# A change to a kernel

A Trainium2 kernel in raw Bass. Each change is traced through the code before it is run; then its result is given, and at the end why.

## The inputs

From the reference program:

~~~python
D_MODEL = 1024
BATCH = 1
SEQ = 256
DEPTH = 2
GRID_W = 64
CTX_LEN = 256
EPS = 1e-6
F_FLOOR = 1e-20
N_MOD = 6
HG_WIDTH = 512
HG_HEADS = 4
HG_DIM = HG_WIDTH // HG_HEADS
CHUNK = 16
SC_WIDTH = 512
SC_HALF = SC_WIDTH // 2
CONV_W = 3
IN_COLS = 5 * HG_WIDTH + 3 * SC_WIDTH
SPLITS = tuple(HG_WIDTH * i for i in range(1, 6)) + (5 * HG_WIDTH + SC_WIDTH, 5 * HG_WIDTH + 2 * SC_WIDTH)
PEER_HEADS = 8
PEER_QDIM = 256
PEER_HALF = PEER_QDIM // 2
N_KEYS = 128
N_EXPERTS = N_KEYS * N_KEYS
PEER_TOPK = 16
PEER_BLOCK = 128
DEPTH_2 = 4
N_MIXERS = 3
N_META = 16
NORM_EPS = 1e-6
FOX_HEADS = 16
FOX_HEAD_DIM = D_MODEL // FOX_HEADS
FOX_Q_BLOCK = 128
FOX_IN = 4 * D_MODEL + FOX_HEADS
GLA_HEADS = 4
GLA_DK = D_MODEL // 2 // GLA_HEADS
GLA_DV = D_MODEL // GLA_HEADS
GLA_GATE_RANK = 16
GLA_GATE_NORMALIZER = 16.0
GLA_CHUNK = 64
GLA_QK = GLA_HEADS * GLA_DK
GLA_V = GLA_HEADS * GLA_DV
GLA_IN = 2 * GLA_QK + 2 * GLA_V + GLA_GATE_RANK
GDN_HEADS = 8
GDN_DK = 128
GDN_DV = 128
def setup_inputs(seed=0):
    out = dict(first_inputs(seed))
    for name, value in second_inputs(seed + 1).items():
        if name != "x":
            out[name + "_2"] = value
    return out
def setup_inputs(seed=0):
    import zlib
    import numpy as np
    out = dict(_drawn_inputs(seed))
    spreads = {}
    factors = {'ctx': 2.673,
     'c_ctx': 3.692,
     'fox_q_gain_2': 8.0,
     'fox_k_gain_2': 8.0,
     'gla_o_gain_2': 4.93,
     'gdn_o_gain_2': 7.38}
    for name, (base, spread) in spreads.items():
        noise = np.random.default_rng([zlib.crc32(name.encode()), seed]).standard_normal(out[name].shape)
        drawn = base * np.exp(spread * noise) if base else spread * noise
        out[name] = __import__('jax').numpy.asarray(drawn.astype(out[name].dtype))
    for name, factor in factors.items():
        out[name] = (out[name] * factor).astype(out[name].dtype)
    return out
~~~

## The kernel

This version passes the check below. Parts that the changes do not touch are left out, as marked.

~~~python
import numpy as np
from collections import namedtuple
from contextlib import ExitStack, contextmanager
from itertools import chain
import concourse.bass as bass
from concourse import mybir
from concourse.alu_op_type import AluOpType as ALU
F32 = mybir.dt.float32
F32R = mybir.dt.float32r
I32 = mybir.dt.int32
U32 = mybir.dt.uint32
ACT = mybir.ActivationFunctionType
AX = mybir.AxisListType.X
P = 128
D = 1024
KD = D // P
EPS = 1e-6
SEQ = 256
TWO = 2 * SEQ
DEPTH = 2
HG_HEADS = 4
# ... lines 22 to 28 left out
T2 = META + SEQ
# ... lines 30 to 33 left out
D_FF = 2816
KF = D_FF // P
# ... lines 36 to 87 left out
class Program:
    def __init__(self, nc):
        self.nc, self.stages, self.used, self.done, self.signals = nc, 0, 0, 0, []
@contextmanager
def stage(k, name, signals, carried=(), pool_computes=False):
    k.stages += 1
    sems = [k.nc.alloc_semaphore(f"{name}_{s}_{k.stages}") for s in signals.split()]
    settle(k, 2)
    k.signals.append(sems + list(carried))
    with k.nc.Block(no_gpsimd_drain=not pool_computes) as block:
        yield block, namedtuple("Signals", signals)(*sems)
def settle(k, kept):
    old = k.signals.pop(0) if len(k.signals) >= kept else []
# ... lines 101 to 104 left out
def sbuf(k, es, name, shape, dtype=F32):
    k.stages += 1
    return es.enter_context(k.nc.sbuf_tensor(f"{name}_{k.stages}", shape, dtype))
# ... lines 108 to 119 left out
def plan_weights(a):
    units = []
    def chunks(w, order):
        for c in order:
            units.append((w[c], w.shape[-1]))
    for l in range(DEPTH):
        chunks(a.w_in[l], (*range(4, 12), *range(4), *range(12, 32)))
# ... lines 127 to 129 left out
        chunks(a.w_out[l], range(8))
        chunks(a.peer_wq[l], range(16))
    for i in range(4):
# ... lines 133 to 135 left out
        chunks(extra[j], range(extra.shape[1]))
        chunks(w_in[j], range(w_in.shape[1]))
        chunks(w_out[j], range(8))
        gate_up = a.w_gate_up_2[i]
        for c in range(KF):
            chunks(gate_up, (c, KF + c))
        for c in range(KD):
            for k0 in range(0, KF, KD):
                n = min(KD, KF - k0) * P
# ... lines 145 to 150 left out
class Norm:
    signals = "squares added sum logged root scaled shifted"
    def __init__(self, k, x, T, gain, shift, out, scaled=False):
        self.k, self.x, self.T, self.gain, self.shift, self.out, self.scaled = k, x, T, gain, shift, out, scaled
    def place(self, es):
        k, T = self.k, self.T
        self.sq = self.out
        self.total = sbuf(k, es, "total", [P, T])
        self.rstd = self.total
        self.bank = k.bank[BANKS - 1][:, 0:T]
    def done(self, s):
        return s.scaled if self.shift is None else s.shifted
# ... lines 163 to 172 left out
    def act_shift(self, act, s, c):
        if self.shift is not None:
# ... lines 175 to 183 left out
    def dve_add(self, dve, s):
        for c in range(1, KD):
# ... lines 186 to 188 left out
            dve.tensor_tensor(self.total[:, :], self.sq[:, 0, :] if c == 1 else self.total[:, :], self.sq[:, c, :],
                              ALU.add).then_inc(s.added, 1)
    def dve_scale(self, dve, s, c):
        if c == 0:
            dve.wait_ge(s.root, 1)
        if self.shift is not None:
            last = dve.tensor_tensor(self.out[:, c, :], self.x[:, c, :], self.rstd[:, :], ALU.mult)
        else:
            for t0, n, g in self.gain(c):
                last = dve.scalar_tensor_tensor(out=self.out[:, c, t0:t0 + n], in0=self.x[:, c, t0:t0 + n], scalar=g,
                                                in1=self.rstd[:, t0:t0 + n], op0=ALU.mult, op1=ALU.mult)
        last.then_inc(s.scaled, 1)
def rms_norm(k, name, x, T, gain, out, sp_side):
    norm = Norm(k, x, T, gain, None, out)
    with ExitStack() as es, stage(k, name, norm.signals + " loaded") as (block, s):
        norm.place(es)
        @block.sync
        def _(sp):
            sp_side(sp, s)
        @block.scalar
        def _(act):
            norm.act_squares(act, s)
            norm.act_root(act, s)
        @block.tensor
        def _(pe):
            norm.pe_sum(pe, s)
        @block.vector
        def _(dve):
            norm.dve_add(dve, s)
            for c in range(KD):
                norm.dve_scale(dve, s, c)
LAG = 4
SIDE_BANKS = (BANKS - 2, BANKS - 1)
class Steps:
    def __init__(self, program):
        self.program = program
        self.need = next(program, None)
    def run(self, evicted, most=2):
        for _ in range(most):
            if self.need is not None and self.need <= evicted:
                self.need = next(self.program, None)
    def finish(self):
        while self.need is not None:
            self.need = next(self.program, None)
def nothing(eng, s):
    return iter(())
def open_weights(k, es):
    k.w_high, k.w_low = (sbuf(k, es, n, [P, SPLIT, D], F32R) for n in ("w_high", "w_low"))
    k.fresh = k.made = k.used
# ... lines 238 to 244 stand in the diff
    made_from, k.made = k.made, min(len(k.units), k.used + (SPLIT - 1 if ahead else 0))
    made_to = k.made
# ... lines 247 to 252 stand in the diff
        unit_of += [(c, j) for j in range(o[0])]
        last_unit.append(len(unit_of) - 1)
    evictions, gone, evicted = [], 0, []
    for u in range(n_units):
        here = []
        while gone < len(outs) and last_unit[gone] <= u and len(here) < 2 and (gain is None or u >= LAG):
            here.append(gone)
            gone += 1
        evictions.append(here)
        evicted.append(gone)
    evictions[-1] += range(gone, len(outs))
    before = lambda u: evicted[u - 1] if u > 0 else 0
    def width(u):
        return k.units[u][1]
    with ExitStack() as es, stage(k, name, "x_high x_low took squares added sum logged root scaled shifted " + signals,
                                  pool_computes=pool_computes) as (block, s):
        if split_x is None:
            high, low = (sbuf(k, es, n, [P, KT, T], F32R) for n in ("x_high", "x_low"))
        else:
            high, low = split_x
        if gain is not None:
            sq = k.H[:, :, 0:T]
            total = sbuf(k, es, "total", [P, T])
            total_bank = k.bank[SIDE_BANKS[1]][:, 0:T]
        rooted = norm is not None and not norm.scaled
        together = 3 if norm is not None else 1
        if rooted:
            norm.place(es)
        @block.sync
        def _(sp):
            if sp_side is not None:
                sp_side(sp, s)
            for u in range(made_from, made_to - ring_kept):
                sp.wait_ge(k.low_made, count(u))
                load_unit(k, sp, u + RING)
            if sp_end is not None:
                sp_end(sp, s)
        if pool_side is not None:
            @block.gpsimd
            def _(pool):
                pool_side(pool, s)
        @block.tensor
        def _(pe):
            steps = None
            if rooted:
                fill(k, pe, 16, 0)
                norm.pe_sum(pe, s)
                fill(k, pe, 14, 0)
            elif norm is not None:
                fill(k, pe, 10, 0)
            elif split_x is None:
                fill(k, pe, 4, 0)
            for u, (c, j) in enumerate(unit_of):
                n, m, t0, nt = outs[c]
                if j == 0 and c >= outs_banks:
                    pe.wait_ge(s.took, c - outs_banks + 1)
                pe.wait_ge(k.low_made, count(first + u))
                slot = (first + u) % SPLIT
                if 0 < u < together:
                    continue
                if u == 0 and together > 1:
                    for v in range(1, together):
                        pe.wait_ge(k.low_made, count(first + v))
                    for t in range(KD):
                        pe.wait_ge(s.x_low, t + 1)
                        ends = []
                        for v in range(together):
                            slot = (first + v) % SPLIT
                            for n_pass, (w, xx) in enumerate(((k.w_high, high), (k.w_high, low), (k.w_low, high))):
                                last = pe.matmul(k.bank[v][0:m, 0:nt], w[:, slot, t * m:(t + 1) * m], xx[:, t, t0:t0 + nt],
                                                 start=(t == 0 and n_pass == 0), stop=(t == KD - 1 and n_pass == 2))
                            ends.append(last)
# ... lines 325 to 338 stand in the diff
                    pe.matmul(total_bank, k.ones, total[:, :], start=True, stop=True).then_inc(s.sum, 1)
                if u == lag:
                    if gain is not None or rooted:
                        pe.wait_ge(s.logged, 1)
                    steps = Steps(pe_side(pe, s))
                if u > lag:
                    steps.run(before(u))
            if steps is not None:
                steps.finish()
            pe.wait_ge(s.took, len(outs) - 2)
            fill(k, pe, tail, (len(outs) - 3) % outs_banks)
        @block.scalar
        def _(act):
            made = made_from
            def make(end):
                nonlocal made
                while made < min(made_to, end):
                    act.wait_ge(k.landed[made % RING], 16 * (made // RING + 1))
                    if made - SPLIT >= fresh:
                        act.wait_ge(k.unit_done, count(made - SPLIT))
                    act.copy(k.w_high[:, made % SPLIT, 0:width(made)], k.ring[:, made % RING, 0:width(made)]).then_inc(k.high_made, 1)
                    made += 1
            if rooted:
                norm.act_squares(act, s)
            make(first + together)
            if rooted:
                norm.act_root(act, s)
            if split_x is None:
                for t in range(KT):
                    if norm is not None:
                        norm.act_shift(act, s, t)
                        act.wait_ge(norm.done(s), t + 1)
                    if gain is None:
                        act.copy(high[:, t, :], x[:, t, :]).then_inc(s.x_high, 1)
                    else:
                        act.mul(high[:, t, :], x[:, t, :], gain[:, t:t + 1]).then_inc(s.x_high, 1)
            make(first + SPLIT)
            if gain is not None:
                for c in range(KD):
                    act.activation(sq[:, c, :], x[:, c, :], ACT.Square).then_inc(s.squares, 1)
            steps = Steps(act_side(act, s))
            for u in range(n_units):
                make(first + u + SPLIT)
                if gain is not None and u == 2:
                    act.wait_ge(s.sum, 1)
# ... lines 384 to 388 left out
            if tables:
                load_tables(act)
        @block.vector
        def _(dve):
            made = made_from
            def make(end):
                nonlocal made
                while made < min(made_to, end):
                    dve.wait_ge(k.high_made, count(made))
                    n = width(made)
                    dve.tensor_tensor(k.w_low[:, made % SPLIT, 0:n], k.ring[:, made % RING, 0:n],
                                      k.w_high[:, made % SPLIT, 0:n].bitcast(F32), ALU.subtract).then_inc(k.low_made, 1)
# ... lines 401 to 406 left out
            if split_x is None:
                for t in range(KT):
                    if rooted and t + 1 < KT:
                        norm.dve_scale(dve, s, t + 1)
                    dve.wait_ge(s.x_high, t + 1)
                    if gain is None:
                        dve.tensor_tensor(low[:, t, :], x[:, t, :], high[:, t, :].bitcast(F32), ALU.subtract).then_inc(s.x_low, 1)
                    else:
                        dve.scalar_tensor_tensor(out=low[:, t, :], in0=x[:, t, :], scalar=gain[:, t:t + 1], in1=high[:, t, :].bitcast(F32),
                                                 op0=ALU.mult, op1=ALU.subtract).then_inc(s.x_low, 1)
            make(first + SPLIT)
            if gain is not None:
                for c in range(1, KD):
# ... lines 420 to 422 left out
                    dve.tensor_tensor(total[:, :], sq[:, 0, :] if c == 1 else total[:, :], sq[:, c, :], ALU.add).then_inc(s.added, 1)
            steps = Steps(dve_side(dve, s))
            for u in range(n_units):
                make(first + u + SPLIT)
                for c in evictions[u]:
                    dve.wait_ge(k.unit_done, count(first + last_unit[c]))
                    if gain is None:
                        evict(dve, c, k.bank[c % outs_banks], s).then_inc(s.took, 1)
                    else:
                        if c == 0:
                            dve.wait_ge(s.root, 1)
                        evict(dve, c, k.bank[c % outs_banks], s, total).then_inc(s.took, 1)
                steps.run(before(u), dve_steps)
            steps.finish()
def copy(k, eng, out, in_):
    if eng is k.nc.scalar:
        return eng.copy(out, in_)
    return eng.tensor_copy(out, in_)
def transpose_chunks(k, name, jobs):
    groups = [jobs[i:i + 4] for i in range(0, len(jobs), 4)]
    with stage(k, name, "turned act_took dve_took") as (block, s):
        @block.tensor
        def _(pe):
            for g, group in enumerate(groups):
                if g >= BANKS:
                    pe.wait_ge((s.act_took, s.dve_took)[g % 2], (g - BANKS) // 2 + 1)
                for i, (out, in_) in enumerate(group):
                    m, n = in_.shape
                    last = pe.transpose(k.bank[g % BANKS][0:n, i * P:i * P + m], in_, k.ident[0:m, 0:m])
                last.then_inc(s.turned, 1)
        def take(eng, mine, took):
            for g, group in enumerate(groups):
                if g % 2 == mine:
                    eng.wait_ge(s.turned, g + 1)
                    for i, (out, in_) in enumerate(group):
                        m, n = in_.shape
# ... lines 459 to 468 left out
def opening(k, a, norm):
    n_groups = MOD_FIRST // 4
    slots = " ".join(f"landed{n}" for n in range(MOD_FIRST))
    with ExitStack() as es, stage(k, "open", slots + " small const tables tokens cleared done took turned biased multiplied order exps subs folded "
                                  + norm.signals) as (block, s):
# ... lines 474 to 483 left out
        def _(sp):
# ... lines 485 to 491 left out
            for dst, src in ((k.both[:, :, :], a.both), (k.fox_b[:, :], a.fox_b), (k.gdn_ab[:, :], a.gdn_ab)):
                sp.dma_start(dst, src).then_inc(s.tables, 16)
# ... lines 494 to 497 left out
            sp.wait_ge(s.tables, 16 * 3)
# ... lines 499 to 539 left out
        def _(dve):
            order = Order(dve, s.order)
            lb = k.small("lb_logits").rearrange("p (l n) -> p l n", l=DEPTH)
            def take(g):
                dve.wait_ge(s.turned, g + 1)
                bias = k.small("b_mod")[:, 4 * g:4 * g + 4].unsqueeze(2).broadcast_to([P, 4, 2])
                dve.tensor_tensor(k.mods[:, 0, 4 * g:4 * g + 4, :], k.bank[4 + g % 2][:, 0:8].rearrange("p (c q) -> p c q", q=2),
                                  bias, ALU.add).then_inc(s.biased, 1)
# ... lines 548 to 556 left out
            order(dve.tensor_tensor(total[:, :], e[:, 0, :], e[:, 1, :], ALU.add))
# ... lines 558 to 560 left out
            order(dve.tensor_tensor(total[:, :], e[:, 0, :], e[:, 1, :], ALU.add))
            order(dve.tensor_tensor(k.lower[:, 0, :], e[:, 0, :], e[:, 0, :], ALU.subtract))
            order(dve.tensor_tensor(k.lower[:, 1, :], total[:, :], e[:, 0, :], ALU.subtract))
            order(dve.tensor_scalar(k.upper[:, :, :], k.lower[:, :, :], -1.0, 1.0, ALU.mult, ALU.add))
            dve.wait_ge(s.const, 16)
            dve.tensor_reduce(k.fold[:, :], k.ident.rearrange("p (four c) -> p c four", four=4), AX, ALU.add).then_inc(s.folded, 1)
# ... lines 567 to 573 left out
def gain_of(k, dve, l, n):
    scale0, name = ((8, "norm1_g"), (32, "norm2_g"))[n]
    gain = k.small(name)[:, l * KD:(l + 1) * KD].unsqueeze(2).broadcast_to([P, KD, 2])
    dve.scalar_tensor_tensor(out=k.gain[:, l, n, :, :], in0=k.mods[:, l, scale0:scale0 + KD, :], scalar=1.0, in1=gain, op0=ALU.add, op1=ALU.mult)
class Modulation:
    bank = (BANKS - 2, BANKS - 1)
# ... lines 580 to 607 left out
        bank = k.bank[self.bank[half]]
# ... lines 609 to 632 left out
    def dve_bias(self, dve):
# ... lines 634 to 638 left out
        for half, own, m in ((0, 0, MOD_FIRST), (1, self.half - 1, DEPTH * 48 - 1)):
            dve.tensor_tensor(mods[:, m, :], self.turned(half)[:, 0, own, :], bias[:, m:m + 1].broadcast_to([P, 2]), ALU.add)
# ... lines 641 to 643 left out
            last = dve.tensor_tensor(part, self.turned(half)[:, :, o0:o0 + self.half - 1, :], by, ALU.add)
# ... lines 645 to 652 left out
class HgrnSide:
    signals = "turned side_took sig gated fed logs order summed"
    def __init__(self, k, l, values, z, sums, low, gate):
        self.k, self.l, self.values, self.z, self.sums, self.low, self.gate = k, l, values, z, sums, low, gate
# ... lines 657 to 666 left out
    def act(self, act, s):
        k, l, z, sums, low = self.k, self.l, self.z, self.sums, self.low
        def gates(n):
# ... lines 670 to 674 left out
            act.activation(sums[:, n, :], sums[:, n, :], ACT.Identity, scale=upper, bias=lower).then_inc(s.gated, 1)
            act.mul(z[:, n, :], z[:, n, :], upper)
        def logs(n):
            act.wait_ge(s.fed, n + 1)
            act.activation(low[:, n, :], low[:, n, :], ACT.Ln, scale=2.0 ** 60)
# ... lines 680 to 708 left out
    def dve(self, dve, s):
        k, sums, low = self.k, self.sums, self.low
# ... lines 711 to 713 left out
        def feed(n):
            dve.wait_ge(s.gated, n + 1)
            dve.tensor_scalar(low[:, n, :], sums[:, n, :], 1e-20, 2.0 ** -60, ALU.max, ALU.min)
            dve.tensor_scalar(sums[:, n, :], sums[:, n, :], 2.0 ** -60, None, ALU.max).then_inc(s.fed, 1)
        def scan(n, cols):
            return dve.tensor_tensor_scan(sums[:, n, cols], one, low[:, n, cols], 0.0, ALU.mult, ALU.add)
        def begin(n):
            dve.wait_ge(s.logs, n + 1)
            order(dve.tensor_tensor(low[:, n, :], sums[:, n, :], low[:, n, :], ALU.add))
            return scan(n, first)
        def end(n):
            last = scan(n, second)
            if n >= HG_HEADS:
                order(last)
                order(dve.tensor_copy(k.back_total[:, n - HG_HEADS:n - HG_HEADS + 1], sums[:, n, TWO - 1:TWO]))
                order(dve.tensor_tensor(sums[:, n, :], low[:, n, :], sums[:, n, :], ALU.subtract))
# ... lines 730 to 743 left out
def hgrn_attention(k, q, key, bc, att, mod=None):
# ... lines 745 to 754 left out
    with ExitStack() as es, stage(k, "attend", "logged keyed minused neighbours apart decayed scaled scored copied took") as (block, s):
# ... lines 756 to 759 left out
        shape = lambda m: [P, HG_HEADS, SEQ // (2 * m), m]
# ... lines 761 to 767 left out
        def far_apart(eng, m, d):
            far = 1 - d
            return eng.tensor_tensor(halves(grow(m), m, far), halves(bc[:, d, :, :], m, far), middle(d, m).broadcast_to(shape(m)), ALU.subtract)
        def near_apart(eng, m, d):
            return eng.tensor_tensor(halves(kh(m), m, d), middle(d, m).broadcast_to(shape(m)), halves(bk[:, d, :, :], m, d), ALU.subtract)
# ... lines 773 to 827 left out
        def _(dve):
# ... lines 829 to 855 left out
            dve.tensor_tensor(kh(0), key[:, 0, :, :], key[:, 1, :, :], ALU.add).then_inc(s.scaled, 1)
# ... lines 857 to 897 left out
def hgrn_outputs(k, s0, q, gate, key, bc, att, from_state, out, conv, mod=None):
    share = mod.share(4 if from_state else 2) if mod else ()
    early, late = (share[:2], share[2:]) if from_state else (share[:0], share)
    with ExitStack() as es, stage(k, "outputs", "grown fed mixed squares sums logged root order conv", pool_computes=True) as (block, s):
# ... lines 902 to 975 left out
def hgrn_states(k, s0, key, bc, mod=None, conv=None):
    share = mod.share(4) if mod else ()
    early, late = share[:2], share[2:]
    with ExitStack() as es, stage(k, "states", "grown fed turned took summed conv", pool_computes=True) as (block, s):
# ... lines 980 to 1026 left out
class ShortConv:
# ... lines 1028 to 1033 left out
    def run(self, pool, s):
# ... lines 1035 to 1040 left out
        for tap in (0, 2):
            order(pool.tensor_tensor(product[:, :, :], u[:, :, :], weights(tap), ALU.mult))
            for c in (slice(0, 2), slice(2, 4)):
# ... lines 1044 to 1050 left out
                last = pool.tensor_tensor(yy[:, :, :, dst], yy[:, :, :, dst], pp[:, :, :, src], ALU.add)
# ... lines 1052 to 1056 left out
def residual_project(k, name, x, gate, seqs):
    t0, t1 = seqs[0] * SEQ, (seqs[-1] + 1) * SEQ
    def evict(dve, c, bank, s):
        for q in seqs:
            half = slice(q * SEQ, (q + 1) * SEQ)
            last = dve.scalar_tensor_tensor(out=k.X[:, c, half], in0=bank[:, q * SEQ - t0:(q + 1) * SEQ - t0],
                                            scalar=gate[:, c, q:q + 1], in1=k.X[:, c, half], op0=ALU.mult, op1=ALU.add)
        return last
    stream(k, name, [(1, P, 0, t1 - t0)] * KD, x[:, :, t0:t1], evict, tables=True)
def token_mixer_1(k, l, norm):
    with ExitStack() as es:
# ... lines 1068 to 1070 left out
        outs = [(1, P, 0, TWO)] * 12 + [(1, P, SEQ, SEQ) if last_layer else (1, P, 0, TWO)] * 20
        with ExitStack() as inner:
            values = sbuf(k, inner, "values", [P, HG_HEADS, TWO])
            open_weights(k, inner)
            def evict(dve, c, bank, s):
                t0, n = outs[c][2:]
                at = c if c < 8 else c - 4
                return dve.tensor_copy(values[:, c - 8, :] if c in range(8, 12) else proj[:, at, t0:t0 + n], bank[:, 0:n])
            gate = lambda c: proj[:, 12 + c, outs[16 + c][2]:TWO]
            side = HgrnSide(k, l, values, proj[:, 0:8, :], H, proj[:, 20:28, :], gate)
            stream(k, "w_in", outs, H[:, :, :], evict, norm=norm, ahead=False, tables=True, signals=side.signals,
                   pe_side=side.pe, act_side=side.act, dve_side=side.dve)
# ... lines 1083 to 1128 left out
class Choice:
# ... lines 1130 to 1158 left out
    def choose(self, dve, s, g):
# ... lines 1160 to 1165 left out
        for kind in range(2):
            if kind == 0:
                sets = list(zip(values, pair(best), pair(where)))
            else:
# ... lines 1170 to 1172 left out
                dve.tensor_tensor(cand[:, :, :], best[:, 0, :].unsqueeze(2).broadcast_to(full),
                                  best[:, 1, :].unsqueeze(1).broadcast_to(full), ALU.add).then_inc(s.step, 1)
# ... lines 1175 to 1177 left out
            for low in (0, 8):
                part8 = slice(low, low + 8)
# ... lines 1180 to 1191 left out
                if low == 0:
# ... lines 1193 to 1222 left out
        for half in range(2):
            last = dve.tensor_reduce(index[:, half, :], hot[:, half, :, :], AX, ALU.add)
# ... lines 1225 to 1228 left out
        dve.scalar_tensor_tensor(out=self.expert[:, i % 2, h * TOPK:(h + 1) * TOPK], in0=index[:, 0, :], scalar=float(N_KEYS),
                                 in1=index[:, 1, :], op0=ALU.mult, op1=ALU.add).then_inc(s.chosen, 1)
def peer(k, a, l, tiles, norm):
    H = k.H
    with ExitStack() as es:
        T0, T = tiles[0] * P, len(tiles) * P
        qr = sbuf(k, es, "qr", [P, 2 * PEER_HEADS, T])
        choice = Choice(k, es)
        early = EarlyRows(k, es, l, 3 if len(tiles) > 2 else SLOTS - 2)
        with ExitStack() as inner:
# ... lines 1239 to 1249 left out
            def act_side(act, s):
# ... lines 1251 to 1256 left out
            def dve_side(dve, s):
# ... lines 1258 to 1267 left out
            stream(k, "peer_wq", [(1, P, 0, T)] * (2 * PEER_HEADS), H[:, :, T0:T0 + T],
                   lambda dve, c, bank, s: dve.tensor_copy(qr[:, c, :], bank[:, 0:T]), norm=norm, ahead=False,
                   signals="keys scored scores step spread chosen grown", pe_side=pe_side, act_side=act_side, dve_side=dve_side, sp_side=sp_side,
                   pool_side=pool_side, lag=LAG - 1, dve_steps=4 if len(tiles) > 2 else 3, ring_kept=RING)
        hT = sbuf(k, es, "hT", [P, len(tiles), D])
        peer_experts(k, a, l, tiles, qr, hT, choice, early)
def peer_experts(k, a, l, tiles, qr, hT, choice, early):
# ... lines 1275 to 1280 left out
    with ExitStack() as es, stage(k, "experts", slots + " hturned hrows scored took step chosen spread grown weights dotted "
# ... lines 1282 to 1315 left out
        def _(pool):
            for n in range(E, N):
# ... lines 1318 to 1322 left out
                if last_user(n) is not None:
# ... lines 1324 to 1430 left out
        def _(dve):
# ... lines 1432 to 1439 left out
            def add_out(i):
# ... lines 1441 to 1443 left out
                for c in range(KD):
                    last = dve.scalar_tensor_tensor(out=k.X[:, c, cols], in0=k.bank[6 + c // 4][:, (c % 4) * P:(c % 4 + 1) * P],
                                                    scalar=k.mods[:, l, 40 + c, t // 2:t // 2 + 1], in1=k.X[:, c, cols],
                                                    op0=ALU.mult, op1=ALU.add)
                last.then_inc(s.added, 1)
            for n in range(N):
# ... lines 1450 to 1460 left out
                dve.tensor_tensor_reduce(junk[:, n % 2, :], slot(n)[:, 0:D], hT[:, i, :], 1.0, 0.0, ALU.mult, ALU.add,
# ... lines 1462 to 1470 left out
    gain = both_ways(lambda c: k.gain[:, l, 0, c, :])
# ... lines 1472 to 1477 left out
    gain = both_ways(lambda c: k.gain[:, l, 1, c, :])
# ... lines 1479 to 1484 left out
def project_residual_2(k, name, x, n_units=1, split_x=None, t0=0, out=None):
    T = T2 - t0
    def sp_end(sp, s):
        for c in range(KD):
            sp.wait_ge(s.took, c + 1)
            sp.dma_start(out[:, c, :], k.Y[:, c, t0:T2]).then_inc(k.stored, 16)
        sp.wait_ge(k.stored, 16 * KD)
    stream(k, name, [(n_units, P, 0, T)] * KD, x,
           lambda dve, c, bank, s: dve.tensor_tensor(k.Y[:, c, t0:T2], bank[:, 0:T], k.Y[:, c, t0:T2], ALU.add),
           split_x=split_x, tables=True, sp_end=None if out is None else sp_end)
def turn_values(k, values, v, at, job):
    bank = lambda c: k.bank[SIDE_BANKS[(job + c) % 2]]
# ... lines 1497 to 1505 left out
    def act_side(act, s):
# ... lines 1507 to 1512 left out
    return pe_side, act_side
def head_norms(k, name, sets, ones, width, mean=True, gated=None):
    chunks = [(x, c) for x, _ in sets for c in range(KD)]
    with ExitStack() as es, stage(k, name, "squares summed logged root normed") as (block, s):
        sq = sbuf(k, es, "sq", [P, len(chunks), T2])
        rstd = sbuf(k, es, "rstd", [P, len(chunks), T2])
        @block.scalar
        def _(act):
            load_tables(act)
            for n, (x, c) in enumerate(chunks):
                act.activation(sq[:, n, :], x[:, c, :], ACT.Square).then_inc(s.squares, 1)
            for n in range(len(chunks)):
# ... lines 1525 to 1527 left out
            for n in range(0, len(chunks), 2):
# ... lines 1529 to 1531 left out
        def _(pe):
            for n in range(len(chunks)):
# ... lines 1534 to 1537 left out
            pe.wait_ge(s.logged, len(chunks) - BANKS + 1)
            fill(k, pe, 20, 0)
        @block.vector
        def _(dve):
            for n in range(0, len(chunks), 2):
                dve.wait_ge(s.root, n // 2 + 1)
                x, c = chunks[n]
                dve.scalar_tensor_tensor(out=x[:, c:c + 2, :], in0=x[:, c:c + 2, :], scalar=sets[n // KD][1], in1=rstd[:, n:n + 2, :],
                                         op0=ALU.mult, op1=ALU.mult).then_inc(s.normed, 1)
            if gated is not None:
                out, gate = gated
                dve.wait_ge(s.normed, len(chunks) // 2)
                dve.tensor_tensor(out, sets[0][0], gate, ALU.mult)
def fox(k, a, j, gain):
    H = k.H
    with ExitStack() as es:
# ... lines 1554 to 1558 left out
        with ExitStack() as inner:
# ... lines 1560 to 1568 left out
            def evict(dve, c, bank, s, root):
# ... lines 1570 to 1581 left out
            def act_side(act, s):
# ... lines 1583 to 1609 left out
            def dve_side(dve, s):
# ... lines 1611 to 1614 left out
                order(dve.tensor_scalar(f[:, 0, :], f[:, 0, :], k.fox_b[:, j:j + 1], None, ALU.add))
# ... lines 1616 to 1620 left out
                order(dve.tensor_tensor_scan(f[:, 1, :], k.ones[0:FOX_HEADS, 0:1].broadcast_to([FOX_HEADS, T2]), f[:, 0, :], 0.0, ALU.mult, ALU.add))
# ... lines 1622 to 1626 left out
            stream(k, "fox_in", [(1, FOX_HEADS, 0, T2)] + [(1, P, 0, T2)] * 32, k.Y[:, :, :], evict, gain=gain, tables=True, tail=10,
                   signals="order absd expd lned head_squares head_summed head_root normed side_took turned",
                   pe_side=pe_side, act_side=act_side, dve_side=dve_side)
        fox_attention(k, q, kk, v, gate, f)
    t0 = META if j == 1 else 0
    project_residual_2(k, "fox_out", H[:, :, t0:T2], t0=t0)
def fox_attention(k, q, kk, v, gate, f):
# ... lines 1634 to 1640 left out
    with ExitStack() as es, stage(k, "attention", "cleared ends_high ends_low high low rows scored lowest exped rcp normed turned copied mixed gated", pool_computes=True) as (block, s):
# ... lines 1642 to 1671 left out
        def score(pe, n):
# ... lines 1673 to 1675 left out
            if kind == "last":
                bank = score_bank(n, 0)
                pe.wait_ge(s.low, 4 * (h + 1))
# ... lines 1679 to 1705 left out
        def mix(pe, n):
# ... lines 1707 to 1710 left out
            if pair >= 2:
                pe.wait_ge(s.gated, pair - 1)
# ... lines 1713 to 1739 left out
        def _(dve):
            def make_low(c):
                for x, high, low in ((q, q_high, q_low), (kk, k_high, k_low)):
                    dve.wait_ge(s.high, 2 * c + (1 if x is q else 2))
                    n = low.shape[2]
                    dve.tensor_tensor(low[:, c, :], x[:, c, 0:n], high[:, c, :].bitcast(F32), ALU.subtract).then_inc(s.low, 1)
            dve.wait_ge(s.cleared, 4)
            for j in range(4):
                dve.wait_ge(s.ends_high, j + 1)
                own, chunks, cols = end_of(j)
                dve.tensor_tensor(end_low[own, chunks, cols], q[own, chunks, 2 * P:T2], end_high[own, chunks, cols].bitcast(F32),
# ... lines 1751 to 1757 left out
            for n in range(NS + 3):
                if n < NS:
# ... lines 1760 to 1763 left out
                    for r in range(rows_of[n]):
                        for i, (cols, mask) in enumerate(parts(n)):
                            if mask is None:
# ... lines 1767 to 1769 left out
                            last = dve.tensor_tensor_reduce(pr[:, b, r, cols], score_bank(n, r)[:, cols], allowed, 1.0, -NEG, ALU.add, ALU.min,
# ... lines 1771 to 1785 left out
                if n >= 3 and steps[n - 3][0] == "pair":
                    pair = steps[n - 3][1]
                    dve.wait_ge(s.mixed, pair + 1)
                    dve.tensor_tensor(H[:, pair, 0:T2], mix_bank(pair)[:, 0:T2], gate[:, pair, :], ALU.mult).then_inc(s.gated, 1)
        @block.scalar
        def _(act):
            def make_high(c):
                act.copy(q_high[:, c, :], q[:, c, 0:2 * P]).then_inc(s.high, 1)
                act.copy(k_high[:, c, :], kk[:, c, :]).then_inc(s.high, 1)
            act.wait_ge(s.cleared, 4)
            for j in range(4):
                own, chunks, cols = end_of(j)
                act.copy(end_high[own, chunks, cols], q[own, chunks, 2 * P:T2]).then_inc(s.ends_high, 1)
# ... lines 1799 to 1830 left out
def gla(k, a, gain):
    H = k.H
    NH = 4
    with ExitStack() as es:
# ... lines 1835 to 1838 left out
        low = sbuf(k, es, "low", [16, T2])
# ... lines 1840 to 1843 left out
        with ExitStack() as inner:
# ... lines 1845 to 1849 left out
            def evict(dve, c, bank, s, root):
                if c == 0:
                    return dve.tensor_tensor(low[:, :], bank[0:16, 0:T2], root[0:16, :], ALU.mult)
# ... lines 1853 to 1860 left out
            def pe_side(pe, s):
                for h in range(NH):
# ... lines 1863 to 1866 left out
                    pe.matmul(side_bank(h), alpha[:, h * P:(h + 1) * P], low[:, :], start=True, stop=True).then_inc(s.made, 1)
# ... lines 1868 to 1870 left out
            def dve_side(dve, s):
                order = Order(dve, s.order)
                bias = k.small("gla_b_alpha_2")
                for h in range(NH):
                    yield 3 + h
                    dve.wait_ge(s.made, h + 1)
                    dve.tensor_scalar(z[:, h, :], side_bank(h), bias[:, h:h + 1], None, ALU.add).then_inc(s.biased, 1)
# ... lines 1878 to 1888 left out
                for h in range(NH):
                    yield 14 + h
                    last = dve.tensor_tensor_scan(b[:, h, :], one, z[:, h, :], 0.0, ALU.mult, ALU.add)
                order(last)
            def act_side(act, s):
# ... lines 1894 to 1904 left out
            stream(k, "gla_in", [(1, 16, 0, T2)] + [(1, P, 0, T2)] * 24, k.Y[:, :, :], evict, gain=gain, tables=True, tail=10,
                   signals="made biased order ready expd lned side_took turned",
                   pe_side=pe_side, act_side=act_side, dve_side=dve_side, pool_side=pool_side, pool_computes=True)
# ... lines 1908 to 1949 left out
    project_residual_2(k, "gla_out", H[:, :, 0:T2])
def gla_attention(k, q, kk, b, att):
# ... lines 1952 to 1954 left out
    with ExitStack() as es, stage(k, "gla_attend", "apart decayed scaled scored took order", pool_computes=True) as (block, s):
# ... lines 1956 to 2050 left out
def gdn(k, a, gain):
    H = k.H
    NH = GDN_HEADS
    with ExitStack() as es:
# ... lines 2055 to 2057 left out
        with ExitStack() as es1:
# ... lines 2059 to 2065 left out
            def evict(dve, c, bank, s, root):
# ... lines 2067 to 2070 left out
            def dve_side(dve, s):
# ... lines 2072 to 2078 left out
                order(dve.tensor_scalar(rows[:, 0, :], rows[:, 0, :], k.gdn_ab[:, 1:2], None, ALU.add))
# ... lines 2080 to 2082 left out
                dve.scalar_tensor_tensor(out=rows[:, 0, :], in0=rows[:, 0, :], scalar=0.0, in1=tmp[:, 0, :], op0=ALU.max, op1=ALU.add)
# ... lines 2084 to 2086 left out
                for t0, n in TILES2:
                    last = dve.tensor_tensor_scan(rows[:, 2, t0:t0 + n], k.ones[0:NH, 0:1].broadcast_to([NH, n]),
                                                  rows[:, 0, t0:t0 + n], 0.0, ALU.mult, ALU.add)
                order(last)
                dve.tensor_tensor(rows[:, 3, :], rows[:, 2, :], rows[:, 1, :], ALU.add)
                for t0, n in TILES2:
                    dve.tensor_scalar(rows[:, 5, t0:t0 + n], rows[:, 2, t0:t0 + n], -1.0, rows[:, 2, t0 + n - 1:t0 + n], ALU.mult, ALU.add)
                for j in range(12):
                    yield 2 * j + 5
                    for back in (1, 2, 3):
# ... lines 2097 to 2100 left out
                        for c in (2 * j, 2 * j + 1):
                            last = dve.scalar_tensor_tensor(out=qkv[:, c, back:T2], in0=raw[:, c, 0:T2 - back], scalar=w[:, 3 - back, c:c + 1],
                                                            in1=qkv[:, c, back:T2], op0=ALU.mult, op1=ALU.add)
# ... lines 2104 to 2113 left out
            def act_side(act, s):
# ... lines 2115 to 2168 left out
            stream(k, "gdn_in", [(1, NH, 0, T2)] * 2 + [(1, P, 0, T2)] * 32, k.Y[:, :, :], evict, gain=gain, tables=True, tail=10,
                   signals="order ready expd lned tap last_tap convolved silued head_squares head_summed head_root normed side_took",
                   pe_side=pe_side, act_side=act_side, dve_side=dve_side)
# ... lines 2172 to 2183 left out
        head_norms(k, "o_norm", [(o[:, :, :], k.small("gdn_o_gain_2")[:, 0:1])], k.ones, P, gated=(H[:, :, 0:T2], gate[:, :, :]))
    project_residual_2(k, "gdn_out", H[:, :, 0:T2])
def heads4(bank, n, m):
    return bank[0:n, :].rearrange("p (h t) -> p h t", h=4)[:, :, 0:m]
def gdn_prepare(k, qkv, rows, A, U, X, XT, qg, last_decay, column, kT, vT, grow):
# ... lines 2189 to 2196 left out
    with ExitStack() as es, stage(k, "gdn_prepare", "high low cleared columns coled rowed eyes filled act_took dve_took", pool_computes=True) as (block, s):
# ... lines 2198 to 2202 left out
        took = (s.dve_took, s.act_took)
# ... lines 2204 to 2211 left out
        def _(dve):
            for n, row in enumerate((32, 96)):
                dve.wait_ge(s.high, n + 1)
                dve.tensor_tensor(sums[row:row + NH, :, :], rows[:, 2:4, :], sums[row - 32:row - 32 + NH, :, :].bitcast(F32), ALU.subtract).then_inc(s.low, 1)
# ... lines 2216 to 2239 left out
        def _(act):
            load_tables(act)
            act.wait_ge(s.cleared, 1)
            for row in (0, 64):
                act.copy(sums[row:row + NH, :, :], rows[:, 2:4, :]).then_inc(s.high, 1)
# ... lines 2245 to 2261 left out
        def _(pe):
# ... lines 2263 to 2272 left out
            pe.wait_ge(s.low, 2)
# ... lines 2274 to 2312 left out
def gdn_inverse(k, U, X, XT, Z):
# ... lines 2314 to 2327 left out
    with ExitStack() as es, stage(k, "gdn_inverse", "masks units cut_dve cut_act masked lower copied joined took turned back", pool_computes=True) as (block, s):
# ... lines 2329 to 2452 left out
        def _(dve):
            dve.tensor_tensor(mask[:, :, :], k.fwd[:, 0:TOP, 0:HALF], k.fwd[:, 0:TOP, HALF:P], ALU.add).then_inc(s.masks, 1)
            cut(dve, 0).then_inc(s.cut_dve, 1)
            dve.tensor_tensor(unit[:, :], k.ident[:, 0:HALF], k.ident[:, HALF:P], ALU.add).then_inc(s.units, 1)
# ... lines 2457 to 2482 left out
def gdn_steps(k, qkv, A, XT, qg, last_decay, column, kT, vT, gate, o, state, R, new):
    NH = GDN_HEADS
    kk = qkv[:, NH:2 * NH, :]
    with ExitStack() as es, stage(k, "gdn_steps", "took_state scaled rest solved new mixed updated kept faded out") as (block, s):
# ... lines 2487 to 2522 left out
        @block.vector
        def _(dve):
            for i, (t0, n) in enumerate(TILES2):
                if i > 0:
                    for g in range(2):
                        dve.wait_ge(s.took_state, 3 * (i - 1) + g + 1)
                        col = column[0:n, i, 2, 4 * g:4 * g + 4].unsqueeze(2).broadcast_to([n, 4, P])
                        dve.tensor_tensor(four(R, g)[0:n], heads4(k.bank[g], n, P), col, ALU.mult).then_inc(s.scaled, 1)
                    for g in range(2):
                        dve.wait_ge(s.scaled, 2 * (i - 1) + g + 1)
                        dve.tensor_tensor(four(R, g)[0:n], vT[0:n, i, 4 * g:4 * g + 4, :], four(R, g)[0:n], ALU.subtract).then_inc(s.rest, 1)
                    if i == 1:
                        dve.wait_ge(s.took_state, 3 * i)
                        dve.tensor_tensor(state[:, :, :], state[:, :, :], last_decay[:, :].unsqueeze(2).broadcast_to([P, NH, P]), ALU.mult).then_inc(s.faded, 1)
                for g in range(2):
                    dve.wait_ge(s.solved, 2 * i + g + 1)
                    dve.tensor_copy(four(new[:, i % 2], g)[0:n], heads4(k.bank[2 + g], n, P)).then_inc(s.new, 1)
                for g in range(2):
                    if i == 0:
                        dve.wait_ge(s.updated, g + 1)
                        dve.tensor_copy(four(state, g), heads4(k.bank[6 + g], P, P)).then_inc(s.kept, 1)
                    if i == 1:
                        dve.wait_ge(s.updated, 2 + g + 1)
                        dve.wait_ge(s.faded, 1)
                        dve.tensor_tensor(four(state, g), four(state, g), heads4(k.bank[6 + g], P, P), ALU.add).then_inc(s.kept, 1)
        @block.scalar
        def _(act):
            act.activation(gate[:, :, :], gate[:, :, :], ACT.Silu)
            for i, (t0, n) in enumerate(TILES2):
                for g in range(2):
                    act.wait_ge(s.mixed, 2 * i + g + 1)
                    act.copy(four(o, g)[:, :, t0:t0 + n], heads4(k.bank[4 + g], P, n)).then_inc(s.out, 1)
def swiglu(k, gain, t0=0, out=None):
    T = T2 - t0
    with ExitStack() as es:
        high, low = (sbuf(k, es, n, [P, KF, T], F32R) for n in ("hidden_high", "hidden_low"))
        gate = sbuf(k, es, "gate", [P, 3, T])
        up = sbuf(k, es, "up", [P, 2, T])
        hidden = sbuf(k, es, "hidden", [P, 3, T])
        def join(dve, j, s):
            dve.wait_ge(s.gated, j + 1)
            dve.wait_ge(s.took, 2 * j + 2)
            dve.tensor_tensor(hidden[:, j % 3, :], gate[:, j % 3, :], up[:, j % 2, :], ALU.mult).then_inc(s.hidden, 1)
        def make_low(dve, j, s):
            dve.wait_ge(s.high, j + 1)
# ... lines 2568 to 2573 stand in the diff
                return dve.tensor_tensor(gate[:, j % 3, :], bank[:, 0:T], root[:, :], ALU.mult)
            if j >= 2:
                make_low(dve, j - 2, s)
            return dve.tensor_tensor(up[:, j % 2, :], bank[:, 0:T], root[:, :], ALU.mult)
        def dve_side(dve, s):
            yield 2 * KF
            join(dve, KF - 1, s)
            for j in (KF - 2, KF - 1):
                make_low(dve, j, s)
        def act_side(act, s):
            for j in range(KF + 1):
                yield 2 * j + 1
                if j < KF:
                    act.wait_ge(s.took, 2 * j + 1)
                    act.activation(gate[:, j % 3, :], gate[:, j % 3, :], ACT.Silu).then_inc(s.gated, 1)
# ... lines 2589 to 2597 stand in the diff
        sp.dma_start(k.alpha[:, :], a.gla_w_alpha2_2[0]).then_inc(s.loaded, 16)
        sp.wait_ge(s.loaded, 32)
    g = k.small("final_g")
    rms_norm(k, "final", k.X[:, :, SEQ:TWO], SEQ, lambda c: [(0, SEQ, g[:, c:c + 1])], k.Y[:, :, META:T2], sp_side)
def second_block(k, a, out):
    gain = lambda name, i: k.small(name)[:, i * KD:(i + 1) * KD]
    for i in range(4):
        before = gain("norm_mix_2", i)
        (lambda: fox(k, a, i // 3, before), lambda: gla(k, a, before), lambda: gdn(k, a, before))[i % 3]()
        if i < 3:
            swiglu(k, gain("norm_ffn_2", i))
        else:
            swiglu(k, gain("norm_ffn_2", i), META, out)
def build(nc, a, out):
    k = Program(nc)
    with ExitStack() as es:
        k.small_sb = sbuf(k, es, "small", [P, N_SMALL])
        k.const_sb = sbuf(k, es, "const", [P, N_CONST])
        k.both = sbuf(k, es, "both", [P, LEVELS + 1, P], I32)
        k.fox_b = sbuf(k, es, "fox_b", [FOX_HEADS, 2])
        k.gdn_ab = sbuf(k, es, "gdn_ab", [GDN_HEADS, 2])
        k.X = sbuf(k, es, "X", [P, KD, TWO])
        k.H = sbuf(k, es, "H", [P, KD, TWO])
        k.ring = sbuf(k, es, "ring", [P, RING, D])
        k.mods = sbuf(k, es, "mods", [P, DEPTH, 48, 2])
        k.gain = sbuf(k, es, "gain", [P, DEPTH, 2, KD, 2])
        k.lower = sbuf(k, es, "lower", [P, DEPTH, 8])
        k.upper = sbuf(k, es, "upper", [P, DEPTH, 8])
        k.back_total = sbuf(k, es, "back_total", [P, HG_HEADS])
        k.qgain = sbuf(k, es, "qgain", [P, 1])
        few = sbuf(k, es, "few", [P, 3])
        k.eps, k.one, k.tiny = few[:, 0:1], few[:, 1:2], few[:, 2:3]
        k.bank = [es.enter_context(nc.psum_tensor(f"bank{i}", [P, 512], F32)) for i in range(BANKS)]
        k.small = lambda name: k.small_sb[:, SMALL[name][0]:SMALL[name][0] + SMALL[name][1]]
        k.const = lambda name: k.const_sb[:, CONST[name][0]:CONST[name][0] + CONST[name][1]]
        k.ident, k.ones, k.ones64, k.causal = (k.const(n) for n in ("ident", "ones", "ones64", "causal"))
        k.fwd = k.const("fwd").rearrange("p (l n) -> p l n", l=LEVELS)
        k.landed = [nc.alloc_semaphore(f"landed{i}") for i in range(RING)]
        k.unit_done = nc.alloc_semaphore("unit_done")
        k.high_made = nc.alloc_semaphore("high_made")
        k.low_made = nc.alloc_semaphore("low_made")
        k.stored = nc.alloc_semaphore("stored")
        k.units = plan_weights(a)
        k.mod_multiplied = nc.alloc_semaphore("mod_multiplied")
        k.mod_took = nc.alloc_semaphore("mod_took")
# ... lines 2643 to 2655 left out
        k.Y = sbuf(k, es, "Y", [P, KD, T2])
# ... lines 2657 to 2662 left out
def features(v):
    return np.asarray(v).reshape(-1, P).T
def weights(w, cols=None):
    w = np.asarray(w)
    *lead, K, N = w.shape
# ... lines 2668 to 2670 left out
def narrow(w):
    w = np.asarray(w)
    *lead, K, n = w.shape
    d = len(lead)
    return np.ascontiguousarray(w.reshape(*lead, K // P, P, n).transpose(*range(d), d + 1, d, d + 2).reshape(*lead, P, K // P * n))
def lay_out(i):
# ... lines 2677 to 2686 left out
    A["fox_b"] = np.ascontiguousarray(i["fox_b_f_2"].T)
    A["gdn_ab"] = np.ascontiguousarray(np.concatenate([i["gdn_a_log_2"], i["gdn_dt_bias_2"]]).T)
    fm = lambda x: np.ascontiguousarray(x.T.reshape(KD, P, -1).transpose(1, 0, 2))
# ... lines 2690 to 2703 left out
def declare(nc, A):
    aps = {n: nc.dram_tensor(f"in_{n}", v.shape, mybir.dt.from_np(v.dtype), kind="ExternalInput").ap() for n, v in A.items()}
# ... lines 2706 to 2718 left out
~~~

## The check

Each version is built for the chip and then run in the instruction-level simulator with its race detector on. The run must end, and the outputs must be finite and agree with the reference within bounds. A version can fail by a data race, a semaphore race, a deadlock, NaN or inf, wrong values, a read of memory that it has not written, or a refusal by the build. The simulator fills memory that was never written with NaN and refuses most reads of bytes that still belong to an earlier tile.

## Change 1, to the kernel above

~~~diff
--- before.py
+++ after.py
@@ -238,7 +238,7 @@
     k.base = k.used - k.done
 def stream(k, name, outs, x, evict, signals="", gain=None, norm=None, split_x=None, ahead=True, tables=False,
            pe_side=nothing, act_side=nothing, dve_side=nothing, tail=3, pool_side=None, sp_side=None, sp_end=None,
-           lag=LAG, dve_steps=2, ring_kept=0, pool_computes=False):
+           lag=LAG, dve_steps=2, ring_kept=0, pool_computes=False, then=None):
     first, n_units = k.used, sum(o[0] for o in outs)
     k.used += n_units
     k.done += n_units
@@ -247,6 +247,7 @@
     fresh, base = k.fresh, k.base
     count = lambda u: u - base + 1
     KT, T = x.shape[1], x.shape[2]
+    turning = len(outs) if then is None else then[0]
     outs_banks = BANKS - len(SIDE_BANKS)
     unit_of, last_unit = [], []
     for c, o in enumerate(outs):
@@ -325,14 +326,18 @@
                     for end in ends:
                         end.then_inc(k.unit_done, 1)
                     continue
-                for i in range(min(KD, KT - j * KD)):
+                x_hi, x_lo = (high, low) if c < turning else then[1]
+                chunks = x_hi.shape[1]
+                for i in range(min(KD, chunks - j * KD)):
                     t = j * KD + i
                     if u == 0 and split_x is None:
                         pe.wait_ge(s.x_low, t + 1)
+                    if c == turning:
+                        then[2](pe, s, t)
                     cols = slice(i * m, (i + 1) * m)
-                    for n_pass, (w, xx) in enumerate(((k.w_high, high), (k.w_high, low), (k.w_low, high))):
+                    for n_pass, (w, xx) in enumerate(((k.w_high, x_hi), (k.w_high, x_lo), (k.w_low, x_hi))):
                         last = pe.matmul(k.bank[c % outs_banks][0:m, 0:nt], w[:, slot, cols], xx[:, t, t0:t0 + nt],
-                                         start=(t == 0 and n_pass == 0), stop=(t == KT - 1 and n_pass == 2))
+                                         start=(t == 0 and n_pass == 0), stop=(t == chunks - 1 and n_pass == 2))
                 last.then_inc(k.unit_done, 1)
                 if gain is not None and u == 2:
                     pe.wait_ge(s.added, KD - 1)
@@ -2568,6 +2573,9 @@
             dve.tensor_tensor(low[:, j, :], hidden[:, j % 3, :], high[:, j, :].bitcast(F32), ALU.subtract).then_inc(s.low, 1)
         def evict(dve, c, bank, s, root):
             j = c // 2
+            if j >= KF:
+                y = k.Y[:, c - 2 * KF, t0:T2]
+                return dve.tensor_tensor(y, bank[:, 0:T], y, ALU.add)
             if c % 2 == 0:
                 if j >= 1:
                     join(dve, j - 1, s)
@@ -2589,9 +2597,16 @@
                 if j >= 1:
                     act.wait_ge(s.hidden, j)
                     act.copy(high[:, j - 1, :], hidden[:, (j - 1) % 3, :]).then_inc(s.high, 1)
-        stream(k, "gate_up", [(1, P, 0, T)] * (2 * KF), k.Y[:, :, t0:T2], evict, signals="gated hidden high low", gain=gain, tail=10,
-               act_side=act_side, dve_side=dve_side)
-        project_residual_2(k, "down", high[:, :, :], 3, split_x=(high, low), t0=t0, out=out)
+        def wait_hidden(pe, s, i):
+            pe.wait_ge(s.low, i + 1)
+        def sp_end(sp, s):
+            for c in range(KD):
+                sp.wait_ge(s.took, 2 * KF + c + 1)
+                sp.dma_start(out[:, c, :], k.Y[:, c, t0:T2]).then_inc(k.stored, 16)
+            sp.wait_ge(k.stored, 16 * KD)
+        stream(k, "feed_forward", [(1, P, 0, T)] * (2 * KF) + [(3, P, 0, T)] * KD, k.Y[:, :, t0:T2], evict,
+               signals="gated hidden high low", gain=gain, tables=True, act_side=act_side, dve_side=dve_side,
+               sp_end=None if out is None else sp_end, then=(2 * KF, (high, low), wait_hidden))
 def join_blocks(k, a):
     def sp_side(sp, s):
         sp.dma_start(k.Y[:, :, 0:META], a.meta).then_inc(s.loaded, 16)
~~~

### Trace

1. The diff, in order.
 - `stream` gains `then=None`. `turning` becomes `len(outs)`, or `then[0]` when given.
 - The PE loop picks `x_hi, x_lo` and `chunks` per output and calls `then[2](pe, s, t)` when `c == turning`. Weight slots and banks `c % outs_banks` keep their formulas.
 - The `swiglu` evict gains a branch for `j >= KF` that adds a bank into `k.Y[:, c - 2*KF, t0:T2]`.
 - The two streams `gate_up` and `down` become one `feed_forward`, with 44 outputs of 1 unit and 8 outputs of 3 units. It gets `wait_hidden` on `s.low`, its own `sp_end` on `s.took`, `tables=True`, and the default tail.

2. Unit table. KF = 22, so outputs 0..43 take units 0..43. Output 44 takes units 44, 45, 46, and output 51 ends at unit 67. `plan_weights` appends 44 gate/up chunks, then per down output slices of 8, 8 and 6 chunks (`n = min(KD, KF - k0) * P`). Those widths fit `min(KD, chunks - j*KD)` = 8, 8, 6 with chunks = 22. For c < 44, chunks = 8 and j = 0, so t runs 0..7 and `stop` falls at t = 7. For c = 44 it falls at t = 21. The arithmetic of each group is right.

3. Bank reuse. There are 6 output banks, so output 44 uses bank 2 and waits `s.took >= 39`, which is output 38 evicted, the previous user of bank 2. Output 51 uses bank 3 and waits for 46, meaning output 45 has left. `total_bank` is a side bank used once, at u == 2. The line `pe.wait_ge(s.took, c - outs_banks + 1)` closes this.

4. Does writing `k.Y` disturb the stream's input? ACT reads Y for `high` and the squares, and DVE reads it for `low`. The chain squares, added, sum, logged, root is complete before the c == 0 evict, through `dve.wait_ge(s.root, 1)`. DVE's read for output `low` is published by `s.x_low`, and PE waited for all 8 before unit 0 finished. Y is first written for c = 44. Each DVE update reads and writes only its own chunk. No overlap remains.

5. DVE schedule by hand. From `len(here) < 2` and `u >= LAG`: u = 4 evicts 0,1; u = 5 evicts 2,3; u = 6 evicts 4,5; u = 7 evicts 6,7; then u evicts output u for 8..43. u = 44 and 45 evict nothing, and u = 46 evicts output 44. So evicted[43] = evicted[44] = evicted[45] = 44 and evicted[46] = 45.
 `dve_side` yields 44. At u = 44, `before(44)` = 44, so it resumes there: `join(21)`, `make_low(20)`, `make_low(21)`. The join needs `s.gated >= 22` and `s.took >= 44`. `make_low(21)` needs `s.high >= 22`. DVE therefore stands at u = 44 until ACT has copied high chunk 21. Before that it has already made low weights up to index first+43+SPLIT, so units 44..46 need no further DVE work for weights, provided SPLIT is at least 3. LAG = 4 and the three units of `together` in distinct slots fit that.

6. ACT schedule. `act_side` yields 2j+1 for j = 0..22. j = 21 yields 43. With evicted[42] = 43 it is due at u = 43 under `before(u)`. It waits took 43, applies Silu (gated = 22), waits hidden 21 (incremented in the evict of c = 42), and copies high[20], making high = 21.
 j = 22 yields 45. Its body waits `s.hidden >= 22` and copies high[21], making high = 22. In the old stream there were only 44 outputs, so 45 was never reached and `finish()` ran this last step. Now there are 52 outputs. When is 45 reached? `before(u)` = evicted[u-1], first 45 at u = 47.

7. What must ACT pass before its u = 47 step? Every trip starts with `make(first + u + SPLIT)`.
 - u = 44: the new weight is first+43+SPLIT, waiting unit_done for unit 43. Met.
 - u = 45: waits unit 44. PE's unit 44 needs low 1..8. Met, since make_low up to 19 ran in the evictions and 20 at u = 44.
 - u = 46: waits unit 45, needing low 16. Met.
 - u = 47: made = first+46+SPLIT. The line `act.wait_ge(k.unit_done, count(made - SPLIT))` waits for unit 46. The bound `made_to` = first+68+SPLIT-1 for `ahead=True` (unless the list of units ends) lies beyond it, so the wait is issued. For the last call the end of the list, first+68, can cap it: index first+46+SPLIT is below first+68 if SPLIT < 22. SPLIT's value is not printed, but each slot is D float32 in two tensors, 8 KiB per partition, so 22 slots would take 176 KiB of the 208 usable and leave no room for X, H and the hidden buffers.

8. Can PE finish unit 46 by then? It runs t = 16..21 with `pe.wait_ge(s.low, t + 1)`. At t = 21 it wants low = 22. That comes from DVE's `make_low(21)`, which wants high = 22. That comes from ACT's j = 22 step, sitting behind ACT's wait for unit 46. The cycle is PE unit 46 → DVE make_low(21) → ACT copy high[21] → ACT make → PE unit 46.

9. Could ACT's step run sooner? Lines 384 to 388, with ACT's `steps.run`, are left out. PE and DVE both pass `before(u)`, and the printed ACT code before them calls `make` first in the trip. Passing `evicted[u]` instead would release the step at u = 46 and avoid the cycle; nothing printed suggests that form. `most` only limits the number of steps and cannot lift the 45 threshold.

10. Remaining places. SP's `sp_end` waits 44+c+1 after the correct eviction and uses `k.stored` as before. SBUF does not grow: `hidden_high`, `hidden_low`, gate, up and hidden already lived beside the stream's split input. The new `tensor_tensor` takes one PSUM and one SBUF input with SBUF output, legal for VectorE: the Trainium skill's PSUM page allows at most one tensor input from PSUM.

11. Weighing: data, banks and operands hold. The finding is a slot-credit cycle at unit 46, certain on any schedule once ACT passes `before(u)`. The first failure forecast is a deadlock, with the unseen ACT run line as the one doubt.

Verdict before the run: it deadlocks (chance of passing: 10 in 100).

### Result

The version deadlocked.

~~~text
DeadlockException: Deadlock detected!
simulate(): machine quiescent with 25 timeline(s) still parked — deadlock:
  core 0 I-25389: parked on SemWait { wait: SyncWait { sync_type: semaphore, id: 108, ant_name: Some("low_made"), wait_mode: sem_ge_imm, wait_value: Some(201), wait_reg: None }, receive_overhead_ns: 0 }
  core 0 I-26678: parked on SemWait { wait: SyncWait { sync_type: semaphore, id: 136, ant_name: Some("feed_forward_low_205"), wait_mode: sem_ge_imm, wait_value: Some(22), wait_reg: None }, receive_overhead_ns: 29 }
  core 0 I-27426: parked on SemWait { wait: SyncWait { sync_type: semaphore, id: 106, ant_name: Some("unit_done"), wait_mode: sem_ge_imm, wait_value: Some(200), wait_reg: None }, receive_overhead_ns: 8 }
  core 0 I-27816: parked on SemWait { wait: SyncWait { sync_type: semaphore, id: 135, ant_name: Some("feed_forward_high_205"), wait_mode: sem_ge_imm, wait_value: Some(22), wait_reg: None }, receive_overhead_ns: 7 }
[cut]
~~~

## Trying a fix

Steps 6 to 8 found this cycle. PE waits `feed_forward_low` 22, DVE `feed_forward_high` 22, ACT `unit_done` 200, unit 46; SP's `low_made` 201 follows. The printed message is cut. The merge turned `yield 2 * j + 1` = 45 into a live threshold; the last copy must fall due at 44.

~~~diff
--- before.py
+++ after.py
@@ -2591,5 +2591,5 @@
         def act_side(act, s):
             for j in range(KF + 1):
-                yield 2 * j + 1
+                yield min(2 * j + 1, 2 * KF)
                 if j < KF:
                     act.wait_ge(s.took, 2 * j + 1)
~~~

With threshold 44, ACT likely takes its last step at u = 44, after a weight wait for unit 43 only. It waits for `join(21)`, which DVE issues before `make_low(21)` at the same trip, so `high` and `low` reach 22 without unit 46. DVE's weight copies for that trip need only ACT's `make` before the step. Counts and buffers stay. The left-out run line, and a race hidden behind the deadlock, remain small doubts. Chance of passing: 88 in 100.

The patched version passed the check.

The run confirms that a threshold of 44 breaks the cycle; the patched version was not run on a chip. The patch cures the fault, and the merged stream stays whole. Given up: ACT's later weight copies now queue behind the wait for `hidden` 22. That this step falls due at u = 44 rests on ACT's left-out run line, as the forecast's "likely" admits.

## Why change 1 failed

The rule comes from the code and the message: a wait must not stand, on its own queue, ahead of the instruction that it indirectly needs.

Before the change the stream had 44 outputs, so the threshold was never reached. The step was left for the end of the stream, where no later unit of that stream depended on it.

A chip would hang too, since its engines wait on the same semaphores (not run).

The trace in hindsight. The forecast was right. Steps 5 to 8 decided it, and they hold. Steps 6 and 9 rested on ACT's left-out run and finish lines; the parked waits fit `before(u)`, and the pass of the patched version, which changes nothing but the late threshold, shows that this threshold was at fault; it does not tell `before(u)` from another form of the run line. Step 7 bounded SPLIT instead of knowing it. If `low_made` 201 is SP waiting for unit 47, DVE stopped after unit 46 = 43 + SPLIT, so SPLIT is 3, well under 22.

To carry over. When two streams are merged, recompute at which unit each side-program step comes due, especially one whose threshold was never reached before and ran only at the end. Then check that no wait ahead of it on its queue needs its result, directly or through other engines.
